# A change to a kernel

A Trainium2 kernel in raw Bass. Each change is traced through the code before it is run; then its result is given, and at the end why.

## The inputs

From the reference program:

~~~python
D_MODEL = 1024
BATCH = 1
SEQ = 512
DEPTH = 1
DEC_BATCH = 8
DEC_SEQ = 1
PAST_LEN = 1024
PAGE_SIZE = 128
HEAD_DIM = 64
N_ATTN_HEADS = 12
D_ATTN = N_ATTN_HEADS * HEAD_DIM
D_CONV = D_MODEL - D_ATTN
CONV_WIDTH = 3
DILATED_BRANCHES = ((128, 1), (512, 4), (2048, 16))
MAX_WINDOW = 2048
ATT_BLOCK = 128
ATTN_SCALE = HEAD_DIM ** -0.5
ROPE_THETA = 10000.0
EPS = 1e-6
N_GROUPS = 4
EXPERTS_PER_GROUP = 8
N_EXPERTS = N_GROUPS * EXPERTS_PER_GROUP
TOP_K_IN_GROUP = 2
D_EXPERT = 256
D_IN_PROJ = 3 * D_ATTN + 3 * D_CONV
SPLITS = (D_ATTN, 2 * D_ATTN, 3 * D_ATTN, 3 * D_ATTN + D_CONV, 3 * D_ATTN + 2 * D_CONV)
kernel_name = "hymba_dilated_window_shortconv_hier_moe_step"
_drawn_inputs = setup_inputs
def setup_inputs(seed: int = 0) -> dict:
    key = jax.random.key(seed)
    ks = jax.random.split(key, 20)
    f32 = jnp.float32
    w_buf = min(MAX_WINDOW, PAST_LEN)
    nrm = lambda kk, shape, scale: jax.random.normal(kk, shape, f32) * scale
    gain = lambda kk, shape: 1.0 + 0.02 * jax.random.normal(kk, shape, f32)
    return {
        "x_prompt": nrm(ks[0], (BATCH, SEQ, D_MODEL), 1.0),
        "x_sample": nrm(ks[1], (DEC_BATCH, DEC_SEQ, D_MODEL), 1.0),
        "cache_k": nrm(ks[2], (DEPTH, DEC_BATCH, w_buf, N_ATTN_HEADS, HEAD_DIM), 1.0),
        "cache_v": nrm(ks[3], (DEPTH, DEC_BATCH, w_buf, N_ATTN_HEADS, HEAD_DIM), 1.0),
        "state_conv": nrm(ks[4], (DEPTH, DEC_BATCH, CONV_WIDTH - 1, D_CONV), 1.0),
        "g_norm_mix": gain(ks[5], (DEPTH, D_MODEL)),
        "w_in": nrm(ks[6], (DEPTH, D_MODEL, D_IN_PROJ), D_MODEL ** -0.5),
        "g_q": gain(ks[7], (DEPTH, HEAD_DIM)),
        "g_k": gain(ks[8], (DEPTH, HEAD_DIM)),
        "w_conv": nrm(ks[9], (DEPTH, CONV_WIDTH, D_CONV), CONV_WIDTH ** -0.5),
        "g_attn_out": gain(ks[10], (DEPTH, D_ATTN)),
        "g_conv_out": gain(ks[11], (DEPTH, D_CONV)),
        "w_out": nrm(ks[12], (DEPTH, D_MODEL, D_MODEL), D_MODEL ** -0.5),
        "g_norm_ffn": gain(ks[13], (DEPTH, D_MODEL)),
        "w_router_group": nrm(ks[14], (DEPTH, D_MODEL, N_GROUPS), D_MODEL ** -0.5),
        "w_router_expert": nrm(ks[15], (DEPTH, D_MODEL, N_EXPERTS), D_MODEL ** -0.5),
        "w_gate": nrm(ks[16], (DEPTH, N_EXPERTS, D_MODEL, D_EXPERT), D_MODEL ** -0.5),
        "w_up": nrm(ks[17], (DEPTH, N_EXPERTS, D_MODEL, D_EXPERT), D_MODEL ** -0.5),
        "w_down": nrm(ks[18], (DEPTH, N_EXPERTS, D_EXPERT, D_MODEL), D_EXPERT ** -0.5),
    }
def setup_inputs(seed=0):
    import zlib
    import numpy as np
    out = dict(_drawn_inputs(seed))
    spreads = {}
    factors = {'g_q': 2.897, 'g_k': 2.823, 'g_conv_out': 3.02, 'g_norm_ffn': 2.791}
    for name, (base, spread) in spreads.items():
        noise = np.random.default_rng([zlib.crc32(name.encode()), seed]).standard_normal(out[name].shape)
        drawn = base * np.exp(spread * noise) if base else spread * noise
        out[name] = __import__('jax').numpy.asarray(drawn.astype(out[name].dtype))
    for name, factor in factors.items():
        out[name] = (out[name] * factor).astype(out[name].dtype)
    return out
~~~

## The kernel

This version passes the check below. Parts that the changes do not touch are left out, as marked.

~~~python
from contextlib import ExitStack
import numpy as np
import concourse.bass as bass
from concourse import mybir
from concourse.alu_op_type import AluOpType as ALU
F32 = mybir.dt.float32
F32R = mybir.dt.float32r
U32 = mybir.dt.uint32
I32 = mybir.dt.int32
ACT = mybir.ActivationFunctionType
AX = mybir.AxisListType
P = 128
SEQ, DEC, D = 512, 8, 1024
NT = SEQ // P
TILES = [P] * NT + [DEC]
KD = D // P
H, DH = 12, 64
DA, DC = H * DH, 256
NP = H // 2
EPS = 1e-6
G, EG, E, F = 4, 8, 32, 256
# ... lines 22 to 27 left out
WSLOTS = 3
OV_PAIRS = 9
TOK = SEQ + DEC
# ... lines 31 to 36 left out
def ds(i, n):
    return bass.ds(i, n)
# ... lines 39 to 86 left out
def build(nc, x_prompt, x_sample, cache_k, cache_v, state_conv, g_norm_mix, w_in, g_q, g_k, w_conv, g_attn_out,
# ... lines 88 to 90 left out
    with ctx:
        def sb(name, shape, dt=F32):
            return ctx.enter_context(nc.sbuf_tensor(name, shape, dt))
# ... lines 94 to 98 left out
        bank = [ctx.enter_context(nc.psum_tensor(f"bank{i}", [P, 512], F32)) for i in range(8)]
        SLOT = 12288
        chunk_floats, x_floats = KD * CW, KD * SEQ
        split, at = {}, 0
        with ExitStack() as under_ring:
            for start, size in ((0, chunk_floats), (chunk_floats, chunk_floats), (2 * chunk_floats, chunk_floats),
                                (SLOT + 6144, chunk_floats), (2 * SLOT, chunk_floats), (2 * SLOT + 4096, x_floats),
                                (2 * SLOT + 8192, x_floats)):
# ... lines 107 to 110 left out
        ring = sb("ring", [P, WSLOTS * SLOT])
        work = sb("work", [P, 8192])
        x = sb("x", [P, NT + 1, D])
        rt = sb("rt", [P, 1600])
        def cut(t, off, *dims):
            n = int(np.prod(dims))
            v = t[:, off:off + n]
            if len(dims) == 2:
                return v.rearrange("p (a b) -> p a b", a=dims[0])
            if len(dims) == 3:
                return v.rearrange("p (a b c) -> p a b c", a=dims[0], b=dims[1])
            if len(dims) == 4:
                return v.rearrange("p (a b c d) -> p a b c d", a=dims[0], b=dims[1], c=dims[2])
            return v
        LOAD_AT = [i * 3072 for i in (0, 1, 2, 0, 1, 2, 1, 2)]
        HIGH_AT = [2 * SLOT, SLOT + 6144, 2 * SLOT, SLOT + 6144, 2 * SLOT, 0, 2 * SLOT, 0]
        wchunk = [cut(ring, at, KD, CW) for at in LOAD_AT]
        w_low = [cut(split[at], 0, KD, CW) for at in LOAD_AT]
        w_high = [cut(split[at], 0, KD, CW) for at in HIGH_AT]
        W_FREE = [None, None, None, 0, 1, 2, 4, 5]
        rope_g = [cut(ring, 9216 + i * 320, NT + 1, DH) for i in range(4)]
        zsq = cut(ring, 10496, CW)
        zn = cut(ring, 10880, CW)
        zcos = cut(ring, 11264, CW)
        zsin = cut(ring, 11648, CW)
        probs_s = cut(ring, 10496, 2, DEC, DEC * H)
        attn_s = cut(ring, 9280, DA)
        scores_sb = [[cut(ring, 3072 + (2 * i + h) * 512, 512) for h in range(2)] for i in range(2)]
        probs_t = [[cut(ring, (2 * i + h) * 512, 512) for h in range(2)] for i in range(2)]
        ysq = cut(ring, 5120, 2, TOK)
        attn = cut(ring, 6160, NT, DA)
        qT = cut(ring, SLOT, NP, SEQ)
        kT = cut(ring, SLOT + 3072, NP, SEQ)
        v_rows = cut(ring, SLOT + 6144, NT, DA)
        xn = cut(ring, SLOT + 6144, NT + 1, D)
        junk_x = cut(ring, SLOT + 11264, D)
        cuT = cut(ring, SLOT + 10256, 2, 2 + SEQ)
        bT = cut(ring, SLOT + 9216, 2, TOK)
        cu_s = cut(ring, SLOT + 11284, 2, 3, DEC)
        gate_cols = cut(ring, SLOT + 11332, 6, DEC)
        gate_rows = [cut(ring, SLOT + 11400 + i * CW, CW) for i in range(2)]
        conv_rows = cut(ring, SLOT + 11400, 512)
        wout = cut(ring, 2 * SLOT, KD, D)
        xT_high = cut(split[2 * SLOT + 8192], 0, KD, SEQ)
        xT = cut(ring, 2 * SLOT + 4096, KD, SEQ)
        xT_low = cut(split[2 * SLOT + 4096], 0, KD, SEQ)
        attnT = cut(ring, 2 * SLOT + 8192, NP, SEQ)
# ... lines 158 to 160 left out
        rot = [cut(work, 5376, CW), cut(work, 5376 + CW, CW), cut(ring, SLOT + 11400, CW)]
        head_out = cut(work, 5376, DA)
        xsT = cut(work, 6144, KD, 32)
        mixsT = cut(work, 6400, KD, 32)
        yT = cut(work, 7152, 2, TOK)
        cos = cut(work, 7152, NT + 1, DH)
        sin = cut(work, 7472, NT + 1, DH)
        hn = [cut(work, i * D, D) for i in range(2)]
# ... lines 169 to 175 stand in the diff
        yo = [cut(work, 4096 + s * D, D) for s in range(WSLOTS)]
        hs = cut(work, 7168, F)
        hgu = cut(work, 7424, F)
        hT = cut(work, 7680, 2, P)
        back = [cut(ring, i * 2048, 2, D) for i in range(NT + 1)]
        ident = sb("ident", [P, P])
        tri = sb("tri", [P, P])
        ones = sb("ones", [P, P])
        NSMALL = AT["limits"][0] + 8 - AT["head"][0]
        small = sb("small", [P, NSMALL])
# ... lines 186 to 188 left out
        def sm(name):
            o, n = AT[name]
# ... lines 191 to 196 stand in the diff
        state_in = cut(rt, 1026, DC)
        wr = sb("wr", [P, KD, G + E])
        logits = sb("logits", [P, NT + 1, G + E])
        st = sb("st", [P, 184])
        pay_sb = sb("pay_sb", [P, NT + 1, 2, 2], U32)
        idx_g = pay_sb[:, 0:2, :, :].rearrange("p t k w -> p (t k w)")[:, 0:WSLOTS]
        tbl = sb("tbl", [P, PAIRS, 2], U32)
        idx = sb("idx", [P, WSLOTS, 2], U32)
        addr = sb("addr", [P, 2, NT + 1], U32)
        flag = sb("flag", [P, 1], I32)
        ov_list = sb("ov_list", [1, 2, 2 * OV_PAIRS], I32)
# ... lines 208 to 219 left out
        ssf, stdf, rf = st[:, 111:116], st[:, 116:121], st[:, 121:126]
# ... lines 221 to 224 left out
        names = """const_in gains_in misc_in x_evac_p wr_in wout_in logc_in
            x_std x_scaled x_turned x_whole x_high x_evac w_high_done w_low_done gains_turned rope_ready pads_zero
            z_done z_squared z_ssq z_std z_copied z_cos z_sin rot_done rot_turned rot_evac v_evac rows_out
            part_done part_evac comb_done comb_read gates_turned gates_read blk_done blk_evac_a blk_evac_v cu_ready conv_done y_squared y_gained ssc_done
# ... lines 229 to 232 left out
            a_squared a_std a_turned a_evac opp_done op_done op_evac opp_evac h_done
            h_std h_scaled h_turned h_evac r_done r_evac
            r_exp1 r_sub r_sub2 r_exp2 assign count_done count_read addr_done list_done scattered tbl_in idx_ready idx_g_ready ov_in
            xg_turned xg_evac gu_done silu_done act_done ht_done ht_evac dn_done dn_evac_a dn_evac_v
            y_ready y_out ov_done gather_go scatter_go dve_link act_link pool_link flag_ready zero_rows""".split()
        S = {n: sem(n) for n in names}
        w_in_s = [sem(f"w_loaded{i}") for i in range(4)]
        kv_in = [sem(f"kv_loaded{i}") for i in range(2)]
        gu_in = [sem(f"gate_up_loaded{i}") for i in range(WSLOTS)]
        dn_in = [sem(f"down_loaded{i}") for i in range(WSLOTS)]
        xg_sem = [sem(f"xg_in{i}") for i in range(WSLOTS)]
        res_sem = [sem(f"res_out{i}") for i in range(WSLOTS)]
# ... lines 245 to 258 left out
        def bc(ap, axis, n, shape):
            return ap.unsqueeze(axis).to_broadcast(shape)
# ... lines 261 to 263 left out
            def step(self, ins):
                self.n += 1
                ins.then_inc(self.s, 1)
                self.eng.wait_ge(self.s, self.n)
# ... lines 268 to 271 left out
        pair_units = [(qt, hp) for qt in reversed(range(NT)) for hp in range(NP)]
# ... lines 273 to 284 left out
        e12 = r(160, 2, T5, E)
        tmp = r(480, 2, T5, E)
        posn = r(800, T5, E)
        total = r(960, E)
        leg, cand, cand2 = r(992, T5, EG), r(1032, T5, EG), r(1072, T5, EG)
        oh1, oh2 = r(1112, T5, EG), r(1152, T5, EG)
        ohg, cg, eg = r(1192, T5, G), r(1212, T5, G), r(1232, T5, G)
# ... lines 292 to 294 left out
        nb, cum_a, cum_b = r(1332, E), r(1364, E), r(1396, E)
        lst, lst2 = r(1428, 2 * OV_PAIRS), r(1446, 2 * OV_PAIRS)
        @block.sync
        def _(sp):
            def cseg(name, dst):
                o, n = AT[name]
                return sp.dma_start(dst, const[:, o:o + n])
            sp.dma_start(x[0:DEC, NT, :], xs_rows).then_inc(x_in[NT], 16)
            for t in range(NT):
# ... lines 304 to 311 stand in the diff
            cseg("cos", cos.rearrange("p a b -> p (a b)")).then_inc(S["misc_in"], 16)
            cseg("sin", sin.rearrange("p a b -> p (a b)")).then_inc(S["misc_in"], 16)
# ... lines 314 to 319 stand in the diff
            cseg("logc", logc).then_inc(S["logc_in"], 16)
# ... lines 321 to 328 stand in the diff
            def cached(b, src, s):
                sp.dma_start(kv[b % 2][:, 0, :], src[b, WBUF - P:WBUF, :]).then_inc(s, 16)
                sp.dma_start(kv[b % 2][0:96, 1, :], src[b, 512:896:4, :]).then_inc(s, 16)
# ... lines 332 to 367 left out
            sp.wait_ge(S["conv_evac"], 1)
            sp.dma_start(conv_prompt[0, 0], conv_rows[0:2, 0:DC]).then_inc(S["conv_out"], 16)
            sp.dma_start(conv_sample[0, :, 1, :], conv_rows[0:DEC, DC:2 * DC]).then_inc(S["conv_out"], 16)
# ... lines 371 to 382 stand in the diff
                gates((a, b), s)
                if i is not None:
                    sp.wait_ge(S["dn_done"], i - 2)
# ... lines 386 to 397 left out
            with sp.Fori(0, 4) as j:
                for s in range(WSLOTS):
# ... lines 400 to 404 left out
            with sp.If(more > 0):
                sp.wait_ge(S["list_done"], 1)
                with sp.Fori(0, OV_PAIRS // 3) as j:
                    for n, s in enumerate((1, 2, 0)):
                        i = 3 * j + 16 + n
                        k = 2 * (3 * j + n)
                        ea = sp.value_load(ov_list[0:1, 0, ds(k, 1)], min_val=0, max_val=E - 1)
                        eb = sp.value_load(ov_list[0:1, 0, ds(k + 1, 1)], min_val=0, max_val=E - 1)
# ... lines 413 to 419 left out
            for m, t in enumerate(LAST):
# ... lines 421 to 425 left out
            for i in range(3):
                sp.wait_ge(rot_out[i], 16 * ROT_STORES[i])
# ... lines 428 to 434 stand in the diff
                pe.wait_ge(S["x_scaled"], t + 2)
                if g >= 3:
                    pe.wait_ge(S["x_whole"], g - 2)
                if g == 0:
                    for k in range(KD):
                        last = pe.transpose(bank[g % 3][:, k * DEC:(k + 1) * DEC], xn[0:DEC, NT, k * P:(k + 1) * P],
                                            ident[0:DEC, 0:DEC])
                else:
                    for k in range(4):
                        o = (4 * half + k) * P
                        last = pe.transpose(bank[g % 3][:, k * P:(k + 1) * P], xn[:, t, o:o + P], ident[:, :])
# ... lines 446 to 448 left out
            def turn_rot(c, t):
# ... lines 450 to 453 left out
                for j in range(3):
                    last = pe.transpose(bank[5][:, j * P:(j + 1) * P], rot[n % 3][:, j * P:(j + 1) * P], ident[:, :])
# ... lines 456 to 463 left out
            def spread_q(b):
# ... lines 465 to 468 left out
                for j in range(2):
                    last = pe.matmul(bank[6 + j][:, 0:CW], ident[0:DEC, b:b + 1].to_broadcast([DEC, P]),
# ... lines 471 to 477 stand in the diff
            def turn_scores():
                pe.wait_ge(S["scores_s"], DEC + 1)
                pe.wait_ge(S["qb_used"], DEC)
                for i in range(2):
                    last = pe.transpose(bank[6][0:DEC * H, i * P:(i + 1) * P], sc[:, i, :], ident[:, :])
# ... lines 483 to 485 left out
            def turn_probs():
                pe.wait_ge(S["soft_done"], 2)
                pe.wait_ge(S["rot_evac"], QK_CHUNKS * NT)
                for i in range(2):
                    pe.transpose(bank[5][:, i * 96:(i + 1) * 96], prob_s[0:DEC * H, i * P:(i + 1) * P],
                                 ident[0:DEC * H, 0:DEC * H])
                pe.transpose(bank[5][0:DEC, 192:192 + DEC * H], self8[0:DEC * H, :], ident[0:DEC * H, 0:DEC * H])\
# ... lines 493 to 503 left out
            def partial_sums(c):
# ... lines 505 to 507 left out
                for k in range(KD):
# ... lines 509 to 514 left out
            for c in range(QKV_CHUNKS):
                pe.wait_ge(S["w_high_done"], 4 * (c + 1))
                for t in range(NT):
# ... lines 518 to 525 left out
                    for k in range(KD):
# ... lines 527 to 530 left out
                    for k in range(KD):
                        last = pe.matmul(bank[n % 3][:, 0:CW], xT_high[:, k, cols], w_low[c][:, k, :],
                                         start=False, stop=(k == KD - 1))
# ... lines 534 to 653 left out
            pe.wait_ge(S["wr_in"], 96)
# ... lines 655 to 660 left out
            for g in range(2 * NT + 1):
                t = g // 2
                if g >= 2:
                    pe.wait_ge(S["a_evac"], g - 1)
                if t < NT:
                    pe.wait_ge(S["o_evac"], NP * NT)
# ... lines 667 to 675 left out
            pe.wait_ge(S["a_evac"], 2 * NT + 1)
            pe.wait_ge(S["y_gained"], 1)
            def turn_h(m):
                n = TILES[ORDER[m]]
                pe.wait_ge(S["h_scaled"], m + 1)
                pe.wait_ge(S["conv_evac"], 1)
                for g in range(2):
                    if m >= 1:
                        pe.wait_ge(S["h_evac"], 2 * m + g - 1)
# ... lines 685 to 688 left out
            def route(m):
                n = TILES[ORDER[m]]
                pe.wait_ge(S["h_evac"], 2 * m + 2)
# ... lines 692 to 699 left out
            def count(b):
# ... lines 701 to 704 left out
                for m in range(m0, m1):
                    here = assigned[:, m * E:(m + 1) * E]
                    o = (m - m0) * 2 * E
                    pe.matmul(bank[7][:, o:o + E], tri[:, :], here, start=True, stop=True)
                    last = pe.matmul(bank[7][:, o + E:o + 2 * E], ones[:, :], here, start=True, stop=True)
# ... lines 710 to 716 left out
            def out_group(m, g):
# ... lines 718 to 725 left out
                else:
                    rng = range(NP) if g < 2 else range(NP, KD)
                    for k in rng:
                        src = attnT[:, k, t * P:(t + 1) * P] if k < NP else yT[:, k - NP, t * P:(t + 1) * P]
# ... lines 730 to 759 left out
            def pair(i, s, turn, first):
                if not first:
                    pe.wait_ge(S["silu_done"], i)
                    pe.wait_ge(S["act_done"], i)
                pe.wait_ge(S["xg_evac"], i + 1)
                pe.wait_ge(gu_in[s], 64 * turn)
# ... lines 766 to 772 stand in the diff
                if not first:
                    pe.wait_ge(S["xg_evac"], i)
                for k in range(KD):
                    last = pe.transpose(bank[k // 4][:, (k % 4) * P:(k % 4 + 1) * P], xg[s][:, k * P:(k + 1) * P], ident[:, :])
                last.then_inc(S["xg_turned"], 1)
            def pair_down(i, s, turn, first):
                pe.wait_ge(dn_in[s], 32 * turn)
                pe.wait_ge(S["act_done"], i + 1)
                for c in range(2):
                    last = pe.transpose(bank[3][:, c * P:(c + 1) * P], hgu[:, c * P:(c + 1) * P], ident[:, :])
# ... lines 783 to 787 left out
                for j in range(2):
                    for c in range(2):
                        for h in range(2):
                            last = pe.matmul(bank[4 + j][64 * h:64 * h + 64, :], hT[:, c, 64 * h:64 * h + 64],
                                             down[s][h][:, c, j * 512:(j + 1) * 512], start=(c == 0), stop=(c == 1))
# ... lines 793 to 797 left out
            with pe.Fori(0, 4) as j:
                for n, s in enumerate((1, 2, 0)):
# ... lines 800 to 812 left out
            with pe.If(more > 0):
                with pe.Fori(0, OV_PAIRS // 3) as j:
                    for n, s in enumerate((1, 2, 0)):
# ... lines 816 to 823 left out
        def _(act):
            chain = Chain(act, S["act_link"])
            act.wait_ge(S["pads_zero"], 1)
            def x_square(t):
                n = TILES[t]
                act.wait_ge(x_in[t], 16)
                chain.step(act.activation(junk_x[0:n, :], x[0:n, t, :], ACT.Square, accum_out=ssx[0:n, t:t + 1]))
# ... lines 831 to 929 left out
            def square_tile(i):
# ... lines 931 to 934 left out
                if i < NT:
                    act.wait_ge(S["o_evac"], NP * (i + 1))
# ... lines 937 to 942 left out
            for p in range(NU + 1):
                if p < NU:
                    qt, hp = pair_units[p]
                    n = (qt + 1) * P
                    if p // NP >= 2 and hp == 0:
                        act.wait_ge(S["o_evac"], NP * (p // NP - 1))
# ... lines 949 to 961 left out
                if p % NP == 4 and p > NP:
                    square_tile(p // NP - 1)
                if p == 12:
                    act.wait_ge(S["conv_done"], 1)
                    act.activation(ysq, yT, ACT.Square).then_inc(S["y_squared"], 1)
# ... lines 967 to 982 left out
            for m, t in enumerate(ORDER):
                n = TILES[t]
                act.wait_ge(S["h_done"], m + 1)
                chain.step(act.activation(junk[0:n, :], x[0:n, t, :], ACT.Square, accum_out=ssf[0:n, t:t + 1]))
# ... lines 987 to 992 left out
            def pair(i, s, turn, first):
                act.wait_ge(S["gu_done"], i + 1)
                if not first:
                    act.wait_ge(S["act_done"], i)
                act.activation(hs, bank[2][:, 0:F], ACT.Silu).then_inc(S["silu_done"], 1)
# ... lines 998 to 1008 left out
            with act.Fori(0, 4) as j:
                for n, s in enumerate((1, 2, 0)):
# ... lines 1011 to 1013 left out
            with act.If(more > 0):
                with act.Fori(0, OV_PAIRS // 3) as j:
                    for n, s in enumerate((1, 2, 0)):
# ... lines 1017 to 1020 left out
        def _(dve):
            chain = Chain(dve, S["dve_link"])
            def tt(out, a, b, op):
                return dve.tensor_tensor(out, a, b, op)
            dve.memset(eps, EPS)
            dve.memset(xsT, 0.0)
            dve.memset(mixsT, 0.0)
            dve.memset(logits[:, :, :], 0.0).then_inc(S["pads_zero"], 1)
            dve.wait_ge(S["pads_zero"], 1)
            dve.wait_ge(S["gains_turned"], 1)
            chain.step(dve.tensor_copy(gains[:, 0:30], bank[7][:, 0:30]))
            def x_scale(t):
                n = TILES[t]
                dve.wait_ge(S["x_std"], 1 if t == NT else t + 2)
                chain.step(dve.reciprocal(rx[0:n, t:t + 1], stdx[0:n, t:t + 1]))
                dve.tensor_scalar(xn[0:n, t, :], x[0:n, t, :], rx[0:n, t:t + 1], None, ALU.mult).then_inc(S["x_scaled"], 1)
            def x_whole(g):
                dve.wait_ge(S["x_turned"], g + 1)
                if g > 0:
                    t, k = (g - 1) // 2, 4 * ((g - 1) % 2)
                    tt(xT[:, k:k + 4, t * P:(t + 1) * P], bank[g % 3][:, :].rearrange("p (a b) -> p a b", a=4),
                       bc(gains[:, k:k + 4], 2, P, [P, 4, P]), ALU.mult).then_inc(S["x_whole"], 1)
                else:
                    tt(xsT[:, :, 0:DEC], bank[g % 3][:, 0:KD * DEC].rearrange("p (a b) -> p a b", a=KD),
                       bc(gains[:, 0:KD], 2, DEC, [P, KD, DEC]), ALU.mult).then_inc(S["x_whole"], 1)
# ... lines 1046 to 1068 left out
            x_whole(7)
            x_whole(8)
            x_low(3)
# ... lines 1072 to 1078 stand in the diff
                dve.scalar_tensor_tensor(rope_g[2 * i], cos, scale, bc(g, 1, T5, [P, T5, DH]), ALU.mult, ALU.mult)
                for a in range(2):
                    b = 1 - a
                    last = dve.scalar_tensor_tensor(rope_g[2 * i + 1][:, :, a * half:(a + 1) * half],
                                                    sin[:, :, a * half:(a + 1) * half], scale,
                                                    bc(g[:, b * half:(b + 1) * half], 1, T5, [P, T5, half]),
# ... lines 1085 to 1087 left out
            def norm_rope(src, w, c, t, k, dst, out_sem, meanwhile=()):
# ... lines 1089 to 1092 left out
                chain.step(dve.reciprocal(zr[0:w, :], zstd[0:w, :]))
                if k >= 1:
                    dve.wait_ge(S["z_sin"], k)
                tt(zn[0:w, :].rearrange(v6, a=6), src.rearrange(v6, a=6), bc(zr[0:w, :], 2, DH, [w, 6, DH]), ALU.mult)\
# ... lines 1097 to 1102 left out
                chain.step(tt(zcos[0:w, :].rearrange(v6, a=6), zn[0:w, :].rearrange(v6, a=6),
                              bc(rope_g[2 * (c // 2)][0:w, t, :], 1, 6, [w, 6, DH]), ALU.mult))
# ... lines 1105 to 1108 left out
            def sample_scores(b):
# ... lines 1110 to 1112 left out
                for j in range(2):
                    last = tt(kb[:, :, j * CW:(j + 1) * CW], kb[:, :, j * CW:(j + 1) * CW],
                              bc(bank[6 + j][:, 0:CW], 1, 2, [P, 2, CW]), ALU.mult)
# ... lines 1116 to 1147 left out
            chain.step(tt(qs[0:DEC, :], qs[0:DEC, :], ks[0:DEC, :], ALU.mult))
# ... lines 1149 to 1151 left out
            chain.step(dve.memset(nm_s, 0.0))
# ... lines 1153 to 1155 left out
            chain.step(dve.tensor_copy(raw_s[0:96, 0:256], bank[6][0:96, 0:256]))
            chain.step(dve.tensor_reduce(raw_s[0:96, 256:257], smask[0:96, :], AX.X, ALU.add))
# ... lines 1158 to 1183 left out
            chain.step(dve.memset(cuT[:, :, 0:2], 0.0))
# ... lines 1185 to 1191 left out
            def convolve(p):
                if p == 3:
                    dve.wait_ge(S["gates_read"], 2)
                    dve.wait_ge(S["cu_ready"], 2)
                    dve.wait_ge(S["blk_evac_v"], 2)
                    chain.step(tt(cu_s[:, :, 2, :], gate_cols[:, 2:4, :], gate_cols[:, 4:6, :], ALU.mult))
                if 4 <= p < 10:
                    j, h = (p - 4) // 2, p % 2
                    tap = gains[:, 24 + 2 * j + h:25 + 2 * j + h]
                    for dst, src in ((yT[:, h, 0:SEQ], cuT[:, h, j:j + SEQ]), (yT[:, h, SEQ:TOK], cu_s[:, h, j, :])):
                        if j == 0:
                            last = dve.tensor_scalar(dst, src, tap, None, ALU.mult)
                        else:
                            last = dve.scalar_tensor_tensor(dst, src, tap, dst, ALU.mult, ALU.add)
                    chain.step(last)
                if p == 10:
                    tt(yT[:, :, 0:SEQ], yT[:, :, 0:SEQ], bT[:, :, 0:SEQ], ALU.mult)
                    tt(yT[:, :, SEQ:TOK], yT[:, :, SEQ:TOK], gate_cols[:, 0:2, :], ALU.mult).then_inc(S["conv_done"], 1)
                if p == 14:
                    dve.wait_ge(S["y_squared"], 1)
                    tt(yT, yT, bc(gains[:, 22:24], 2, TOK, [P, 2, TOK]), ALU.mult).then_inc(S["y_gained"], 1)
                if p == 15:
                    dve.wait_ge(S["y_gained"], 1)
                    dve.tensor_copy(mixsT[:, NP:KD, 0:DEC], yT[:, :, SEQ:TOK])
            dve.wait_ge(S["pv_s"], 1)
            for i in range(3):
                dve.wait_ge(rot_out[i], 16 * ROT_STORES[i])
            for j in range(2):
                dve.scalar_tensor_tensor(head_out[0:96, j * CW:(j + 1) * CW].rearrange("p (a b) -> p a b", a=6),
                                         bank[6 + j][0:96, 0:CW].rearrange("p (a b) -> p a b", a=6), rden_s[0:96, :],
                                         bc(sm("head")[0:96, 6 * j:6 * j + 6], 2, DH, [96, 6, DH]), ALU.mult, ALU.mult)\
                    .then_inc(S["head_done"], 1)
            for p in range(NU + 3):
# ... lines 1225 to 1238 left out
                if p >= 3:
# ... lines 1240 to 1242 left out
                    chain.step(dve.reciprocal(rden[u % 2], den[:, (2 * u) % 24:(2 * u) % 24 + 2]))
                    tt(attn[:, qt, 2 * hp * DH:2 * (hp + 1) * DH].rearrange("p (a b) -> p a b", a=2),
                       bank[6 + u % 2][:, 0:P].rearrange("p (a b) -> p a b", a=2),
                       bc(rden[u % 2], 2, DH, [P, 2, DH]), ALU.mult).then_inc(S["o_evac"], 1)
# ... lines 1247 to 1249 left out
            for g in range(2 * NT + 1):
                t = g // 2
                dve.wait_ge(S["a_turned"], g + 1)
                if t < NT:
                    k = 3 * (g % 2)
                    tt(attnT[:, k:k + 3, t * P:(t + 1) * P], bank[g % 2][:, 0:CW].rearrange("p (a b) -> p a b", a=3),
                       bc(gains[:, 16 + k:19 + k], 2, P, [P, 3, P]), ALU.mult).then_inc(S["a_evac"], 1)
                else:
                    tt(mixsT[:, 0:NP, 0:DEC], bank[g % 2][:, 0:NP * DEC].rearrange("p (a b) -> p a b", a=NP),
                       bc(gains[:, 16:16 + NP], 2, DEC, [P, NP, DEC]), ALU.mult).then_inc(S["a_evac"], 1)
            dve.wait_ge(S["a_std"], 1)
            dve.reciprocal(ra[:, 0:NT], stda[:, 0:NT])
            chain.step(dve.reciprocal(ra[0:DEC, NT:NT + 1], stda[0:DEC, NT:NT + 1]))
            dve.wait_ge(S["conv_std"], 1)
            def h_copy(m):
                n = TILES[ORDER[m]]
                for g in range(2):
                    dve.wait_ge(S["h_turned"], 2 * m + g + 1)
# ... lines 1268 to 1274 stand in the diff
            def first_max(vals, m, c_, out, n):
                w = vals.shape[1]
                step(dve.tensor_reduce(m, vals, AX.X, ALU.max))
                step(tt(c_, vals, bc(m, 2, n, [P, w, n]), ALU.is_equal))
                step(tt(c_, c_, bc(iota[:, 0:n], 1, w, [P, w, n]), ALU.mult))
                step(dve.tensor_reduce(mn[:, 0:w], c_, AX.X, ALU.min))
                step(tt(out, c_, bc(mn[:, 0:w], 2, n, [P, w, n]), ALU.is_equal))
            def r_copy(m):
                n = TILES[ORDER[m]]
                dve.wait_ge(S["r_done"], m + 1)
                dve.tensor_copy(logits[0:n, m, :], bank[6][0:n, 0:G + E]).then_inc(S["r_evac"], 1)
            def choose(b):
# ... lines 1287 to 1291 left out
                first_max(logits[:, here, 0:G], gm[:, here], cg[:, here, :], o, G)
                if b == 0:
                    step(tt(o, o, bc(sm("valid"), 2, G, [P, 2, G]), ALU.mult))
                t4 = tmp[:, 0, here, :].rearrange("p t (g e) -> p t g e", g=G)
                step(tt(t4, logits[:, here, G:G + E].rearrange("p t (g e) -> p t g e", g=G), bc(o, 3, EG, [P, w, G, EG]), ALU.mult))
# ... lines 1297 to 1300 left out
                for i, oh in enumerate((oh1, oh2)):
                    step(tt(e12[:, i, here, :].rearrange("p t (g e) -> p t g e", g=G), bc(o, 3, EG, [P, w, G, EG]),
                            bc(oh[:, here, :], 2, G, [P, w, G, EG]), ALU.mult))
                tt(assigned[:, m0 * E:m1 * E].rearrange("p (t e) -> p t e", t=w), e12[:, 0, here, :], e12[:, 1, here, :], ALU.add)\
                    .then_inc(S["assign"], 1)
                for dst, by in ((mr, sm("mainrow")), (ov, sm("ovrow"))):
                    for i in range(2):
                        last = tt(tmp[:, i, here, :], e12[:, i, here, :], bc(by, 1, w, [P, w, E]), ALU.mult)
                    step(last)
                    step(dve.tensor_reduce(dst[:, :, here], tmp[:, :, here, :], AX.X, ALU.add))
            def place(b):
# ... lines 1312 to 1314 left out
                for m in range(m0, m1):
                    o = (m - m0) * 2 * E
                    step(tt(posn[:, m, :], total, bank[7][:, o:o + E], ALU.add))
                    step(tt(total, total, bank[7][:, o + E:o + 2 * E], ALU.add))
# ... lines 1319 to 1339 left out
            def h_scale(m):
                t = ORDER[m]
                n = TILES[t]
                dve.wait_ge(S["op_evac"], 4 * m + 4)
                dve.engine_nop().then_inc(S["h_done"], 1)
                dve.wait_ge(S["h_std"], m + 1)
# ... lines 1346 to 1352 stand in the diff
                h_scale(m)
            h_copy(0)
            add_group(2, 0)
# ... lines 1356 to 1386 left out
            lg = logits[:, :, 0:G]
            step(tt(eg, lg, bc(gm, 2, G, [P, T5, G]), ALU.subtract))
# ... lines 1389 to 1399 left out
            def tokens(i, s):
                dve.wait_ge(S["xg_turned"], i + 1)
                if not isinstance(i, int) or i > 0:
# ... lines 1403 to 1415 stand in the diff
                dve.wait_ge(S["dn_done"], i + 1)
                dve.tensor_copy(yo[s][:, 512:D], bank[5][:, :]).then_inc(S["dn_evac_v"], 1)
            tokens(0, 0)
# ... lines 1419 to 1422 left out
            with dve.Fori(0, 3) as j:
                for n, s in enumerate((1, 2, 0)):
# ... lines 1425 to 1434 left out
            with dve.If(more > 0):
# ... lines 1436 to 1441 left out
                big = cut(rt, 0, E, 8)
                lstep(tt(big[0:1], bc(total[0:1, :], 2, 8, [1, E, 8]), bc(sm("limits")[0:1, :], 1, E, [1, E, 8]), ALU.is_gt))
# ... lines 1444 to 1446 left out
                for sh in (1, 2, 4, 8, 16):
                    lstep(dve.tensor_copy(b[0:1, 0:sh], a[0:1, 0:sh]))
                    lstep(tt(b[0:1, sh:E], a[0:1, sh:E], a[0:1, 0:E - sh], ALU.add))
# ... lines 1450 to 1458 left out
                lstep(dve.tensor_scalar(lst[0:1, :], lst[0:1, :], float(E - 1), None, ALU.min))
                lstep(dve.tensor_copy(ov_list[0:1, 0, :], lst[0:1, :]))
                dve.tensor_copy(ov_list[0:1, 1, :], lst2[0:1, :]).then_inc(S["list_done"], 1)
                with dve.Fori(0, OV_PAIRS // 3) as j:
                    for n, s in enumerate((1, 2, 0)):
# ... lines 1464 to 1468 left out
            for m, t in enumerate(LAST):
# ... lines 1470 to 1477 left out
        def _(pool):
# ... lines 1479 to 1513 left out
            def dispatch(b):
                pool.wait_ge(S["addr_done"], b + 1)
                if b == 0:
                    pool.wait_ge(S["wr_in"], 96)
# ... lines 1518 to 1524 left out
            for m, t in enumerate(ORDER):
                pool.wait_ge(S["h_scaled"], m + 1)
                pool.dma_start(hn_rows[t * P:t * P + TILES[t], :], hn[m % 2][0:TILES[t], :]).then_inc(hn_sem[m % 2], 16)
# ... lines 1528 to 1530 left out
            pool.wait_ge(S["h_evac"], 2 * NT + 2)
# ... lines 1532 to 1537 left out
            pool.wait_ge(S["pool_link"], WSLOTS)
            pool.wait_ge(S["scattered"], 160)
            pool.dma_start(tbl[:, :, :], table[0:E * SL].rearrange("(p i) w -> p i w", i=PAIRS)).then_inc(S["tbl_in"], 16)
            pool.wait_ge(S["tbl_in"], 16)
            def gather(s, tokens):
                pool.sem_inc(S["gather_go"], 1)
                pool.indirect_dma_start(xg[s], None, hn_rows, bass.IndirectOffsetOnAxis(tokens, 0),
                                        bounds_check=TOK - 1, oob_is_err=False).then_inc(xg_sem[s], 16)
# ... lines 1546 to 1550 left out
            def scatter(i, s, of_table=True):
                pool.wait_ge(S["dn_evac_a"], i + 1)
                if of_table:
                    pool.tensor_copy(idx[:, s, :], tbl[:, ds(i, 1), :].rearrange("p i w -> p (i w)")).then_inc(S["idx_ready"], 1)
# ... lines 1555 to 1577 left out
            with pool.If(more > 0):
                pool.wait_ge(S["list_done"], 1)
                with pool.Fori(0, OV_PAIRS // 3) as j:
                    for n, s in enumerate((1, 2, 0)):
                        i = 3 * j + 16 + n
                        k2 = 2 * (3 * j + n)
                        for h in range(2):
                            row = pool.value_load(ov_list[0:1, 1, ds(k2 + h, 1)], min_val=0, max_val=TABLE - SL)
                            pool.dma_start(idx[h * SL:(h + 1) * SL, s, :], table[ds(row, SL), :]).then_inc(S["ov_in"], 16)
# ... lines 1587 to 1612 left out
~~~

## The check

Each version is built for the chip and then run in the instruction-level simulator with its race detector on. The run must end, and the outputs must be finite and agree with the reference within bounds. A version can fail by a data race, a semaphore race, a deadlock, NaN or inf, wrong values, a read of memory that it has not written, or a refusal by the build. The simulator fills memory that was never written with NaN and refuses most reads of bytes that still belong to an earlier tile.

## Change 1, to the kernel above

~~~diff
--- before.py
+++ after.py
@@ -169,7 +169,7 @@
         hnT = [cut(work, 2048 + i * D, KD, P) for i in range(2)]
         junk = cut(work, 4096, D)
         partial_o = cut(work, 5120, D)
-        gate_up = [[cut(ring, s * SLOT + h * 4096, KD, 2 * F) for h in range(2)] for s in range(WSLOTS)]
+        gate_up = [[cut(ring, s * SLOT + h * 4096, 2, KD, F) for h in range(2)] for s in range(WSLOTS)]
         down = [[cut(ring, s * SLOT + 8192 + h * 2048, 2, D) for h in range(2)] for s in range(WSLOTS)]
         xg = [cut(work, s * D, D) for s in range(WSLOTS)]
         xgT = cut(work, 3072, KD, P)
@@ -191,6 +191,7 @@
             o -= AT["head"][0]
             return small[:, o:o + n]
         gains = sb("gains", [P, 32])
+        gain_f = sb("gain_f", [P, KD])
         gain_rows = cut(rt, 1540, 60)
         gain_in = cut(work, 3072, P)
         gqk = cut(work, 3200, 2, DH)
@@ -304,8 +305,7 @@
                 sp.dma_start(x[:, t, :], x_rows[t]).then_inc(x_in[t], 16)
                 if t == 0:
                     cseg("ident", ident[:, :]).then_inc(S["const_in"], 16)
-                    for r, (g, n) in enumerate(((g_norm_mix, 8), (g_norm_ffn, 8), (g_attn_out, 6), (g_conv_out, 2))):
-                        r0 = (0, 8, 16, 22)[r]
+                    for r0, g, n in ((0, g_norm_mix, 8), (16, g_attn_out, 6), (22, g_conv_out, 2)):
                         sp.dma_start(gain_in[r0:r0 + n, :], g[0].rearrange("(k p) -> k p", p=P)).then_inc(S["gains_in"], 16)
                     sp.dma_start(gain_in[24:30, :], w_conv[0].rearrange("j (k p) -> (j k) p", p=P)).then_inc(S["gains_in"], 16)
             sp.dma_start(wchunk[0], w_in_v[:, :, 0:CW]).then_inc(w_in_s[0], 16)
@@ -314,6 +314,7 @@
             sp.dma_start(gqk[:, 0, :], g_q[0].partition_broadcast(P)).then_inc(S["misc_in"], 16)
             sp.dma_start(gqk[:, 1, :], g_k[0].partition_broadcast(P)).then_inc(S["misc_in"], 16)
             sp.dma_start(state_in[0:2 * DEC, :], state_conv[0].rearrange("b j c -> (b j) c")).then_inc(S["misc_in"], 16)
+            sp.dma_start(gain_f[:, :], g_norm_ffn[0].rearrange("(p k) -> p k", p=P)).then_inc(S["misc_in"], 16)
             sp.dma_start(small[:, :], const[:, AT["head"][0]:AT["head"][0] + NSMALL]).then_inc(S["misc_in"], 16)
             for c in range(1, WRING):
                 sp.dma_start(wchunk[c], w_in_v[:, :, c * CW:(c + 1) * CW]).then_inc(w_in_s[c % 4], 16)
@@ -321,8 +322,8 @@
             cseg("slogc", slogc).then_inc(S["logc_in"], 16)
             cseg("tri", tri[:, :]).then_inc(S["wr_in"], 16)
             cseg("ones", ones[:, :]).then_inc(S["wr_in"], 16)
-            sp.dma_start(wr[:, :, 0:G], w_router_group[0].rearrange("(k p) n -> p k n", p=P)).then_inc(S["wr_in"], 16)
-            sp.dma_start(wr[:, :, G:G + E], w_router_expert[0].rearrange("(k p) n -> p k n", p=P)).then_inc(S["wr_in"], 16)
+            sp.dma_start(wr[:, :, 0:G], w_router_group[0].rearrange("(p k) n -> p k n", p=P)).then_inc(S["wr_in"], 16)
+            sp.dma_start(wr[:, :, G:G + E], w_router_expert[0].rearrange("(p k) n -> p k n", p=P)).then_inc(S["wr_in"], 16)
             sp.dma_start(pay_sb[:, :, :, :].rearrange("p t k w -> p (t k w)"), pay).then_inc(S["wr_in"], 16)
             sp.dma_start(table.rearrange("(p n) w -> p (n w)", p=P), empty).then_inc(S["wr_in"], 16)
             sp.dma_start(conv_sample[0, :, 0, :], state_conv[0, :, 1, :]).then_inc(S["conv_out"], 16)
@@ -371,12 +372,12 @@
             def gates(experts, s, which=(0, 1)):
                 for h in which:
                     e = experts[h]
-                    for w, o in ((w_gate, 0), (w_up, F)):
-                        sp.dma_start(gate_up[s][h][:, :, o:o + F],
-                                     w[0, ds(e, 1)].rearrange("e (k p) f -> p (e k) f", p=P)).then_inc(gu_in[s], 16)
+                    for o, w in enumerate((w_gate, w_up)):
+                        sp.dma_start(gate_up[s][h][:, o, :, :],
+                                     w[0, ds(e, 1)].rearrange("e (p k) f -> p (e k) f", p=P)).then_inc(gu_in[s], 16)
             def downs(experts, s):
                 for h, e in enumerate(experts):
-                    sp.dma_start(down[s][h], w_down[0, ds(e, 1)].rearrange("e (k p) n -> p (e k) n", p=P)).then_inc(dn_in[s], 16)
+                    sp.dma_start(down[s][h], w_down[0, ds(e, 1)].rearrange("e (p k) n -> p (e k) n", p=P)).then_inc(dn_in[s], 16)
             def expert(a, b, s, i=None):
                 if i is not None:
                     sp.wait_ge(S["gu_done"], i - 2)
@@ -428,7 +429,7 @@
         @block.tensor
         def _(pe):
             pe.wait_ge(S["const_in"], 16)
-            pe.wait_ge(S["gains_in"], 80)
+            pe.wait_ge(S["gains_in"], 64)
             pe.transpose(bank[7][:, 0:30], gain_in[0:30, :], ident[0:30, 0:30]).then_inc(S["gains_turned"], 1)
             for g in range(2 * NT + 1):
                 t, half = (g - 1) // 2, (g - 1) % 2
@@ -471,7 +472,7 @@
                                      qs[0:DEC, j * CW:(j + 1) * CW], start=True, stop=True)
                 last.then_inc(S["qb_done"], 1)
             def turn_state():
-                pe.wait_ge(S["misc_in"], 96)
+                pe.wait_ge(S["misc_in"], 112)
                 for h in range(2):
                     last = pe.transpose(bank[4][:, h * 16:h * 16 + 16], state_cols(h), ident[0:16, 0:16])
                 last.then_inc(S["state_turned"], 1)
@@ -766,7 +767,7 @@
                 for k in range(KD):
                     for h in range(2):
                         last = pe.matmul(bank[2][64 * h:64 * h + 64, :], xgT[:, k, 64 * h:64 * h + 64],
-                                         gate_up[s][h][:, k, :], start=(k == 0), stop=(k == KD - 1))
+                                         gate_up[s][h][:, :, k, :], start=(k == 0), stop=(k == KD - 1))
                 last.then_inc(S["gu_done"], 1)
             def turn_tokens(i, s, turn, first):
                 pe.wait_ge(xg_sem[s], turn)
@@ -1072,7 +1073,7 @@
             x_low(4)
             for i in range(4):
                 low(0, i)
-            dve.wait_ge(S["misc_in"], 96)
+            dve.wait_ge(S["misc_in"], 112)
             half = DH // 2
             for i, scale in ((0, DH ** -0.5), (1, 1.0)):
                 g = gqk[:, i, :]
@@ -1268,7 +1269,7 @@
                     if m >= 2:
                         dve.wait_ge(S["r_done"], m - 1)
                     tt(hnT[m % 2][:, 4 * g:4 * g + 4, 0:n], bank[4 + g][:, :].rearrange("p (a b) -> p a b", a=4)[:, :, 0:n],
-                       bc(gains[:, 8 + 4 * g:12 + 4 * g], 2, n, [P, 4, n]), ALU.mult).then_inc(S["h_evac"], 1)
+                       bc(gain_f[:, 4 * g:4 * g + 4], 2, n, [P, 4, n]), ALU.mult).then_inc(S["h_evac"], 1)
             iota = sm("iota")
             step = chain.step
             stt = dve.scalar_tensor_tensor
@@ -1346,7 +1347,9 @@
                 step(dve.reciprocal(rf[0:n, t:t + 1], stdf[0:n, t:t + 1]))
                 if m >= 2:
                     dve.wait_ge(hn_sem[m % 2], 16 * (m // 2))
-                dve.tensor_scalar(hn[m % 2][0:n, :], x[0:n, t, :], rf[0:n, t:t + 1], None, ALU.mult).then_inc(S["h_scaled"], 1)
+                dve.tensor_scalar(hn[m % 2][0:n, :].rearrange("n (k q) -> n k q", k=KD),
+                                  x[0:n, t, :].rearrange("n (q k) -> n k q", k=KD), rf[0:n, t:t + 1], None, ALU.mult)\
+                    .then_inc(S["h_scaled"], 1)
             for m in (0, 1):
                 for g in range(4):
                     add_group(m, g)
@@ -1403,13 +1406,15 @@
                     dve.wait_ge(S["gu_done"], i)
                 for g in range(2):
                     last = tt(xgT[:, 4 * g:4 * g + 4, :], bank[g][:, :].rearrange("p (a b) -> p a b", a=4),
-                              bc(gains[:, 8 + 4 * g:12 + 4 * g], 2, P, [P, 4, P]), ALU.mult)
+                              bc(gain_f[:, 4 * g:4 * g + 4], 2, P, [P, 4, P]), ALU.mult)
                 last.then_inc(S["xg_evac"], 1)
             def hidden(i, first):
                 dve.wait_ge(S["silu_done"], i + 1)
                 if not first:
                     dve.wait_ge(S["ht_done"], i)
-                tt(hgu, hs, bank[2][:, F:2 * F], ALU.mult).then_inc(S["act_done"], 1)
+                by_half = "p (q c) -> p c q"
+                tt(hgu.rearrange("p (c q) -> p c q", c=2), hs.rearrange(by_half, c=2),
+                   bank[2][:, F:2 * F].rearrange(by_half, c=2), ALU.mult).then_inc(S["act_done"], 1)
             def result(i, s, turn):
                 if turn is not None:
                     dve.wait_ge(res_sem[s], turn)
~~~

### Trace

1. The diff, in order.
- `gate_up` view becomes [2, KD, F] per half instead of [KD, 2F].
- New tensor `gain_f` [P, 8].
- `gain_in` loads: `g_norm_ffn` is dropped, leaving four loads on `gains_in`.
- New load of `gain_f` with "(p k) -> p k" on `misc_in`.
- `wr` loads use (p k).
- `gates` and `downs` sources use (p k).
- PE waits `gains_in` 64 instead of 80.
- `misc_in` waits go from 96 to 112, in PE `turn_state` and in DVE.
- The gate/up matmul operand is `gate_up[s][h][:, :, k, :]`.
- `h_copy` and `tokens` multiply by `gain_f`.
- `h_scale` writes `hn` permuted.
- `hidden` writes `hgu` permuted.

2. Feature order of the FFN input. `h_scale` writes `hn` viewed "n (k q) -> n k q" from `x` viewed "n (q k) -> n k q". Column k*128+q of `hn` therefore holds feature 8q+k. For k=0, columns 0..127 hold features 0, 8, ..., 1016. For k=3, q=5, column 389 holds feature 43. For k=7, q=127, column 1023 holds feature 1023. `tokens` data is transposed by `xg[s][:, k * P:(k + 1) * P]`, so partition q of block k is feature 8q+k. `gain_f[p, k]` is g[8p+k], and `gates` puts row 8p+k at partition p, block k. `wr` is loaded by the same rule. `hn_rows` carries permuted rows and its gathered copies are consumed through `xg`, so both routes agree. The transpose lines in `turn_h` are left out; unchanged blocks of 128 would match. `x` itself stays unpermuted.

3. The gate/up view. Each half is 2*8*256 = 4096 floats at `s * SLOT + h * 4096`, so it ends at s*SLOT+8192, where `down` begins. `gate_up[s][h][:, o, :, :]` is [P, 8, 256], which matches the source [p, (e k)=8, 256]. For k=0 the moving operand [:, :, 0, :] is [128, 2, 256]: 256 gate values, then 256 up values 2048 floats later. This gives 512 columns into `bank[2]`, one 2 KiB bank. Later dimensions are element steps inside the partition, so the pattern is legal. For k=7 the up block ends at 2048+7*256+256 = 4096, inside the half. `bank[2][:, 0:F]` is still gate and F:2F is up.

4. Does the hidden width line up with `down`? Output column c*128+q of `hgu` takes hs[2q+c] times up[2q+c]. For c=1, q=127, that is column 255 from feature 255. The PE transposes block c to partitions q, holding feature 2q+c. `downs` loads row 2p+k at partition p, block k. The product pairs equal features, and the down output keeps natural column order. One operand is in PSUM (`bank[2]`) and one in SBUF, which VectorE may take. This closes on arithmetic.

5. `misc_in` counting. Printed increments are cos, sin, two `gqk`, `state_in`, `gain_f` and `small`: seven times 16 = 112. Both printed waits ask for 112, the full total, so none can be met by a subset of the loads. DVE passes this wait before the `rope_g` writes, and its later `h_copy` and `tokens` reads of `gain_f` follow in the same stream. The new buffer is written in full, 128 by 8, before its first printed read.

6. `gains_in` counting. The loop issues three loads, for r0 = 0, 16 and 22, and `w_conv` adds one: 4*16 = 64. `pe.wait_ge(S["gains_in"], 64)` needs all four. The count closes; coverage of the bytes is a separate question.

7. Which rows of `gain_in` are written before the PE reads them? The writes:
- r0=0, n=8: rows 0..7.
- r0=16, n=6: rows 16..21.
- r0=22, n=2: rows 22..23.
- `w_conv`: 3*2 = 6 rows, 24..29.

Rows 8..15 were covered by the removed `(g_norm_ffn, 8)` entry at r0=8. The read is unchanged: `pe.transpose(bank[7][:, 0:30], gain_in[0:30, :], ident[0:30, 0:30])`, which includes rows 8..15, 128 floats each.

8. Does anything else fill those bytes? `gain_in` is `cut(work, 3072, P)`, floats 3072..3199 of `work`. The printed early memsets reach `eps`, `xsT` (work 6144..6399), `mixsT` (from 6400) and `logits`; none reaches 3072. `gqk` starts at 3200. `xgT` and `hnT[1]` overlay 3072 but are written much later, in the FFN. `work` is its own allocation, separate from the `split` tensors placed under the ring. Early Pool lines are left out, and no printed line shows them covering these bytes. So 8*128 floats are never written before this transpose.

9. Consequence of the read. `out = in.T @ identity` is the Trainium skill's TensorE account of a transpose. Taken as products, a NaN in contraction rows 8..15 times zero spreads to all 30 columns. Taken as a pure move, it reaches columns 8..15. DVE then executes `tensor_copy(gains[:, 0:30], bank[7][:, 0:30])`, which reads those columns whatever the spread. Only the later consumers of gains 8..15 moved to `gain_f`; the transpose and the copy did not shrink. The hole is therefore read on every schedule, near the start.

10. Remaining places. Retired columns: printed consumers use gains 0..7, 16..21, 22..23 and 24..29, so there is no leftover user of 8..15 beyond the copy. The `wr_in` count stays at six loads = 96: tri, ones, two `wr`, `pay_sb` and `table`. `gu_in` still gets four loads per pair (64) and `dn_in` two (32). `hn` reuse keeps its `hn_sem` wait, and `hgu` reuse keeps `ht_done`. `gain_f` adds 32 bytes per partition; `NSMALL` and other sizes are left out, so the total cannot be formed.

11. Weighing. The permutation is consistent through router, gate, up and down, and the semaphore totals match. The certain fault is the transpose of `gain_in[0:30, :]` with rows 8..15 unwritten; it depends on no timing and precedes every other use. The expected first failure is that read of never-written memory. A report worded as NaN from the fill is the nearest alternative. A pass would need the poisoned columns to travel unnoticed and stay confined to 8..15.

Verdict before the run: it reads memory that it has not written, or goes out of bounds (chance of passing: 10 in 100).

### Result

The version produced NaN or inf.

~~~text
NonfiniteError: bank7 has 1024 nan elements, 26.666666666666668%
~~~

## Trying a fix

Step 7 found it: `bank7`'s 1024 nan elements are 128 partitions times columns 8..15, which is 8/30 or 26.67 percent, so step 9's narrower spread holds. Rows 8..15 need data; restoring their load and its count leaves every `gains` column where its readers expect it.

~~~diff
--- before.py
+++ after.py
@@ -306,5 +306,5 @@
                 if t == 0:
                     cseg("ident", ident[:, :]).then_inc(S["const_in"], 16)
-                    for r0, g, n in ((0, g_norm_mix, 8), (16, g_attn_out, 6), (22, g_conv_out, 2)):
+                    for r0, g, n in ((0, g_norm_mix, 8), (8, g_norm_ffn, 8), (16, g_attn_out, 6), (22, g_conv_out, 2)):
                         sp.dma_start(gain_in[r0:r0 + n, :], g[0].rearrange("(k p) -> k p", p=P)).then_inc(S["gains_in"], 16)
                     sp.dma_start(gain_in[24:30, :], w_conv[0].rearrange("j (k p) -> (j k) p", p=P)).then_inc(S["gains_in"], 16)
@@ -430,5 +430,5 @@
         def _(pe):
             pe.wait_ge(S["const_in"], 16)
-            pe.wait_ge(S["gains_in"], 64)
+            pe.wait_ge(S["gains_in"], 80)
             pe.transpose(bank[7][:, 0:30], gain_in[0:30, :], ident[0:30, 0:30]).then_inc(S["gains_turned"], 1)
             for g in range(2 * NT + 1):
~~~

Rows 0..29 of `gain_in` are then written by five loads, and the wait for 80 takes all five before the transpose. `gain_f` and the new feature order stay, and the extra columns have no printed reader beyond the copy. What remains is a fault that the early stop hid: a left-out wait on `misc_in` still at 96, or a left-out reader of `hn` in the old order. Neither is likely. Chance of passing: 87 in 100.

The patched version passed the check.

The pass confirms that filling rows 8 to 15 again, with the wait back at 80, ends the NaN; the two hunks were not run apart, and the patched version was not run on a chip. It cures the fault. It gives up the removal of one load: `g_norm_ffn` is loaded into `gain_in` as well as `gain_f`, though no printed line uses `gains` 8 to 15. The left-out waits that the forecast feared did not fail.

## Why change 1 failed

The deciding rule is the check's: memory that was never written holds NaN, so each row that `gain_in[0:30, :]` names needs a writer before the transpose, as long as the copy of `bank[7][:, 0:30]` reads the column it moves to. The lowered wait of 64 was correct for four loads but protected nothing in rows that no load owned. Before the change, the `g_norm_ffn` entry at row 8 and the wait for 80 protected the same transpose.

On a chip (not run) the rows hold leftover bytes, and no printed consumer uses `gains` 8 to 15, so harm there is unsettled.

The trace in hindsight. The forecast was right in cause and place. Step 7 decided it, by listing the rows that the four loads write against the unchanged read. Step 9 left two cases open, and the simulator settled for the narrower one: a spread to all 30 columns would have made 3840 NaN elements. Step 11 expected a report of a never-written read and called NaN "the nearest alternative"; NaN is what came. Step 8 rested on left-out Pool lines, and the result supports it. Step 2 left `turn_h` open; the patched version keeps that layout change and its values agree. The end that step 3 gives for each half, s*SLOT+8192, is that of the second half only; the first ends at s*SLOT+4096, where the second begins.

To carry over. When a load is removed from a buffer packed by rows, list the rows still written against the rows that each remaining read names, even where the later users of the removed rows have moved elsewhere. A corrected semaphore count does not show that the bytes are covered.
